# A change to a kernel

A Trainium2 kernel in Tile for eight cores. Each change is traced through the code before it is run; then its result is given, and at the end why.

## The inputs

From the reference program:

~~~python
D_MODEL = 1024
BATCH = 1
SEQ = 512
DEPTH = 2
HEAD_DIM = 64
N_HEADS = D_MODEL // HEAD_DIM
A_KV_HEADS = 4
CMP_BLOCK = 32
CMP_STRIDE = 16
CMP_HIDDEN = 256
SEL_BLOCK = 64
N_SELECT = 16
WINDOW_A = 512
QUERY_BLOCK = 128
B_KV_HEADS = 2
WINDOW_B = 128
N_A_LAYERS = max(1, DEPTH // 2)
D_FF = 2816
CONV_WIDTH = 3
ROPE_THETA = 10000.0
EPS = 1e-6
NEG = -1e30
FORCE = 1e6
A_SPLIT = [N_HEADS * HEAD_DIM] + [A_KV_HEADS * HEAD_DIM] * 6 + [3 * N_HEADS]
A_IN_COLS = sum(A_SPLIT)
kernel_name = 'hybrid_nsa_swa_sink_yoco_convffn'
_drawn_inputs = setup_float32
def setup_float32(seed: int = 0) -> dict:
    key = jax.random.key(0)
    ks = jax.random.split(key, 18)
    d = D_MODEL
    n_a = N_A_LAYERS
    n_b = DEPTH - N_A_LAYERS
    f32 = jnp.float32
    def w(k, shape, fan_in):
        return jax.random.normal(k, shape, f32) * (fan_in ** -0.5)
    def gain(k, shape):
        return 1.0 + 0.02 * jax.random.normal(k, shape, f32)
    return {
        'x': jax.random.normal(ks[0], (BATCH, SEQ, d), f32),
        'norm_attn': gain(ks[1], (DEPTH, d)),
        'norm_ffn': gain(ks[2], (DEPTH, d)),
        'a_w_in': w(ks[3], (n_a, d, A_IN_COLS), d),
        'a_cmp_pos': 0.1 * jax.random.normal(ks[4], (n_a, 2, CMP_BLOCK, HEAD_DIM), f32),
        'a_cmp_w1': w(ks[5], (n_a, 2, CMP_BLOCK * HEAD_DIM, CMP_HIDDEN), CMP_BLOCK * HEAD_DIM),
        'a_cmp_w2': w(ks[6], (n_a, 2, CMP_HIDDEN, HEAD_DIM), CMP_HIDDEN),
        'a_w_out': w(ks[7], (n_a, d, d), d),
        'kv_norm': gain(ks[8], (d,)),
        'b_w_kv': w(ks[9], (d, 2 * B_KV_HEADS * HEAD_DIM), d),
        'b_w_q': w(ks[10], (n_b, d, d), d),
        'b_sinks': jax.random.normal(ks[11], (n_b, N_HEADS), f32),
        'b_w_out': w(ks[12], (n_b, d, d), d),
        'ffn_w_in': w(ks[13], (DEPTH, d, 2 * D_FF), d),
        'ffn_conv_w': w(ks[14], (DEPTH, CONV_WIDTH, 2 * D_FF), CONV_WIDTH),
        'ffn_conv_b': 0.02 * jax.random.normal(ks[15], (DEPTH, 2 * D_FF), f32),
        'ffn_w_out': w(ks[16], (DEPTH, D_FF, d), D_FF),
        'final_norm': gain(ks[17], (d,)),
    }
def setup_float32(seed=0):
    import zlib
    import numpy as np
    out = dict(_drawn_inputs(seed))
    spreads = {}
    factors = {'norm_attn': 7.632,
     'norm_ffn': 2.674,
     'kv_norm': 8.0,
     'b_sinks': 31.344,
     'ffn_conv_b': 2.68,
     'final_norm': 8.248}
    for name, (base, spread) in spreads.items():
        noise = np.random.default_rng([zlib.crc32(name.encode()), seed]).standard_normal(out[name].shape)
        drawn = base * np.exp(spread * noise) if base else spread * noise
        out[name] = jnp.asarray(drawn.astype(out[name].dtype))
    for name, factor in factors.items():
        out[name] = (out[name] * factor).astype(out[name].dtype)
    return out
def setup_inputs():
    return {k: jnp.asarray(v).astype(jnp.bfloat16) for k, v in setup_float32(0).items()}
~~~

## The kernel

This version passes the check below.

~~~python
from contextlib import ExitStack
import numpy as np
import ml_dtypes
import concourse.bass as bass
from concourse import mybir
dt = mybir.dt
ALU = mybir.AluOpType
AF = mybir.ActivationFunctionType
AX = mybir.AxisListType
BF, F16, F32 = dt.bfloat16, dt.float16, dt.float32
P = 128
T = 4
NCH = 2
CT = T // NCH
TK = CT * 16
CW = CT * 128
G8 = [list(range(8))]
NEG = -1e30
EPS = 1e-6
RS = 64.0 / 9.0
MT = [(0, 128), (128, 128), (256, 96)]
def input_shard_spec():
    return {}
def _tables():
    half = 32
    inv = np.float32(10000.0) ** (-np.arange(half, dtype=np.float32) / np.float32(half))
    ang = np.arange(512, dtype=np.float32)[:, None] * inv[None, :]
    cos = np.cos(ang).astype(np.float32).reshape(4, 128, 32).transpose(1, 0, 2)
    sin = np.sin(ang).astype(np.float32).reshape(4, 128, 32).transpose(1, 0, 2)
    sins = np.concatenate([-sin, sin], axis=2)
    cang = (np.arange(32, dtype=np.float32) * 16 + 31)[:, None] * inv[None, :]
    ccos = np.zeros((128, 32), np.float32)
    csin = np.zeros((128, 64), np.float32)
    ccos[:32] = 0.5 * np.cos(cang)
    csin[:32, :32] = -0.5 * np.sin(cang)
    csin[:32, 32:] = 0.5 * np.sin(cang)
    row = (np.arange(128) >= 31).astype(np.float32)[:, None]
    ident = np.eye(128, dtype=np.float32)
    c32 = np.concatenate(
        [cos.reshape(128, 128), sins.reshape(128, 256), ccos, csin, row, ident], axis=1
    )
    q = np.arange(128)[:, None]
    k = np.arange(128)[None, :]
    prev = np.where(k > q, 0.0, NEG)
    cur = np.where(k <= q, 0.0, NEG)
    cm = np.zeros((128, 4, 32))
    for t in range(4):
        e = np.arange(32)[None, :] * 16 + 31
        cm[:, t, :] = np.where(e <= t * 128 + q, 0.0, NEG)
    bfm = np.concatenate([ident, prev, cur, cm.reshape(128, 128)], axis=1).astype(ml_dtypes.bfloat16)
    sel = (np.arange(128)[:, None] % 16 == np.arange(16)[None, :]).astype(np.float16)
    f16m = np.concatenate([ident.astype(np.float16), sel], axis=1)
    c16 = np.concatenate([bfm, f16m.view(ml_dtypes.bfloat16)], axis=1)
    return np.ascontiguousarray(c32), np.ascontiguousarray(c16)
def kernel(tc, ins, outs):
    nc = tc.nc
    V, S, PE, PO, SY = nc.vector, nc.scalar, nc.tensor, nc.gpsimd, nc.sync
    dbg = ins.get("_dbg", {})
    pid = SY.partition_id()
    grp = pid // 2
    grpB = pid // 4
    c32, c16 = _tables()
    c32d = nc.inline_tensor(c32, name="c32")
    c16d = nc.inline_tensor(c16, name="c16")
    with tc.sbuf_pool(name="w", bufs=1) as wp, tc.sbuf_pool(name="a", bufs=1) as ap_, \
            tc.sbuf_pool(name="r", bufs=3) as rp, \
            tc.psum_pool(name="mm", bufs=3) as pmm, tc.psum_pool(name="ps", bufs=3) as pss, \
            tc.psum_pool(name="po", bufs=1) as poo, ExitStack() as es_:
        early = ExitStack()
        ep = early.enter_context(tc.sbuf_pool(name="e", bufs=1))
        def et(shape, d, name):
            return ep.tile(shape, d, name=name)
        def wt(shape, d, name):
            return wp.tile(shape, d, name=name)
        def mm(shape, d=F32, name="mm"):
            return pmm.tile(shape, d, name="mmt", tag="mm")
        def ds(a, n):
            return bass.ds(a, n)
        xs = [et([P, 1024], BF, f"x{t}") for t in range(T)]
        x2 = ins["x"][0]
        wA = et([P, 8, 518], BF, "wA")
        wv3 = ins["a_w_in"][0].rearrange("(k p) c -> p k c", p=P)
        k16 = wt([P, c16.shape[1]], BF, "k16")
        gn = wt([48, P], BF, "gn")
        def ld_wa(i):
            base = [1536, 2048, 1024, 1280, 1792, 2304][i]
            SY.dma_start(out=wA[:, :, 128 + 64 * i:192 + 64 * i], in_=wv3[:, :, ds(grp * 64 + base, 64)])
        wmt = wt([P, 512], BF, "wmt")
        V.memset(wmt[:], 0.0)
        pob = [poo.tile([P, 512], F32, name=f"pob{i}") for i in range(2)]
        def warm(n, rhs=None):
            for i in range(n):
                r_ = wmt[:, 0:128] if rhs is None else rhs
                PE.matmul(pob[0][:, 384:384 + r_.shape[-1]], wmt[:, 0:128], r_, start=True, stop=True)
        pw = mm([P, 512])
        for i in range(8):
            PE.matmul(pw[:], wmt[:, 0:128], wmt[:], start=True, stop=True)
        S.dma_start(out=xs[0][:], in_=x2[0:P, :])
        S.dma_start(out=gn[0:16, :], in_=ins["norm_attn"][:, :].rearrange("l (k p) -> (l k) p", p=P))
        S.dma_start(out=k16[:], in_=c16d[:, :])
        SY.dma_start(out=wA[:, :, 0:128], in_=wv3[:, :, ds(pid * 128, 128)])
        ld_wa(0)
        ld_wa(1)
        S.dma_start(out=xs[1][:], in_=x2[P:2 * P, :])
        S.dma_start(out=gn[16:32, :], in_=ins["norm_ffn"][:, :].rearrange("l (k p) -> (l k) p", p=P))
        S.dma_start(out=gn[32:40, :], in_=ins["kv_norm"][:].rearrange("(k p) -> k p", p=P))
        S.dma_start(out=gn[40:48, :], in_=ins["final_norm"][:].rearrange("(k p) -> k p", p=P))
        for t in (2, 3):
            SY.dma_start(out=xs[t][:], in_=x2[t * P:(t + 1) * P, :])
        k32 = wt([P, c32.shape[1]], F32, "k32")
        SY.dma_start(out=k32[:], in_=c32d[:, :])
        for i in range(2, 6):
            ld_wa(i)
        SY.dma_start(out=wA[:, :, 512:518], in_=wv3[:, :, ds(pid * 6 + 2560, 6)])
        w1 = et([P, 32, 256], BF, "w1")
        for a in range(2):
            SY.dma_start(out=w1[64 * a:64 * a + 64, :, :],
                         in_=ins["a_cmp_w1"][0, a].rearrange("(i d) h -> d i h", d=64))
        posn = wt([32, 2, 64], BF, "posn")
        SY.dma_start(out=posn[:], in_=ins["a_cmp_pos"][0].rearrange("a i d -> i a d"))
        w2 = wt([P, 2, 2, 64], BF, "w2")
        for a in range(2):
            SY.dma_start(out=w2[:, a, :, :], in_=ins["a_cmp_w2"][0, a].rearrange("(h p) d -> p h d", p=P))
        xo = [wt([TK, 1024], BF, f"xo{c}") for c in range(NCH)]
        for t in range(T):
            SY.dma_start(out=xo[t // CT][16 * (t % CT):16 * (t % CT) + 16, :], in_=x2[ds(pid * 16 + t * P, 16), :])
        wo = [wt([P, 8, 1024], BF, "wo0"), None]
        SY.dma_start(out=wo[0][:], in_=ins["a_w_out"][0].rearrange("(k p) c -> p k c", p=P))
        fin = [wt([P, 8, 704], BF, "fin0"), None]
        fout = [wt([P, 3, 1024], BF, "fout0"), None]
        cvn = wt([8, 704], BF, "cvn")
        def load_ffn(l):
            v = ins["ffn_w_in"][l].rearrange("(k p) c -> p k c", p=P)
            for s in range(2):
                SY.dma_start(out=fin[l][:, :, 352 * s:352 * s + 352], in_=v[:, :, ds(pid * 352 + 2816 * s, 352)])
            o = ins["ffn_w_out"][l]
            SY.dma_start(out=fout[l][:, 0:2, :], in_=o[ds(pid * 352, 256), :].rearrange("(k p) c -> p k c", p=P))
            SY.dma_start(out=fout[l][0:96, 2, :], in_=o[ds(pid * 352 + 256, 96), :])
        for l in range(2):
            for s in range(2):
                SY.dma_start(out=cvn[4 * l:4 * l + 3, 352 * s:352 * s + 352],
                             in_=ins["ffn_conv_w"][l][:, ds(pid * 352 + 2816 * s, 352)])
                SY.dma_start(out=cvn[4 * l + 3:4 * l + 4, 352 * s:352 * s + 352],
                             in_=ins["ffn_conv_b"][l:l + 1, ds(pid * 352 + 2816 * s, 352)])
        load_ffn(0)
        wB = wt([P, 8, 256], BF, "wB")
        SY.dma_start(out=wB[:, :, 0:128], in_=ins["b_w_q"][0].rearrange("(k p) c -> p k c", p=P)[:, :, ds(pid * 128, 128)])
        bkv = ins["b_w_kv"][:, :].rearrange("(k p) c -> p k c", p=P)
        for s in range(2):
            SY.dma_start(out=wB[:, :, 128 + 64 * s:192 + 64 * s], in_=bkv[:, :, ds(grpB * 64 + 128 * s, 64)])
        snk = wt([P, 2], BF, "snk")
        SY.dma_start(out=snk[:], in_=ins["b_sinks"][0, ds(pid * 2, 2)].partition_broadcast(P))
        identb = k16[:, 0:128]
        mprev = k16[:, 128:256]
        mcur = k16[:, 256:384]
        mband = k16[:, 128:384]
        def cmask(t):
            return k16[:, 384 + 32 * t:384 + 32 * t + 31]
        ident16 = k16[:, 512:640].bitcast(F16)
        sel = k16[:, 640:656].bitcast(F16)
        cos = k32[:, 0:128].rearrange("p (t d) -> p t d", t=4)
        sins = k32[:, 128:384].rearrange("p (t d) -> p t d", t=4)
        ccos = k32[:, 384:416]
        csin = k32[:, 416:480]
        rowv = k32[:, 480:481]
        identf = k32[:, 481:609]
        ones = wt([P, P], BF, "ones")
        V.memset(ones[:], 1.0 / 1024.0)
        gT = wt([P, 48], F32, "gT")
        pg = mm([P, 48], BF)
        PE.transpose(pg[:, 0:16], gn[0:16, :], identb[0:16, 0:16])
        S.copy(gT[:, 0:16], pg[:, 0:16])
        for k in range(8):
            warm(2, wA[:, k, 0:128])
        cv = wt([P, 6, 8], F32, "cv")
        def conv_params():
            pg = mm([P, 48], BF)
            PE.transpose(pg[:], gn[:], identb[0:48, 0:48])
            S.copy(gT[:, 16:48], pg[:, 16:48])
            for s in range(2):
                for m, (o, n) in enumerate(MT):
                    pc = mm([P, 8], BF)
                    PE.transpose(pc[0:n, :], cvn[0:8, 352 * s + o:352 * s + o + n], identb[0:8, 0:8])
                    if s == 0:
                        S.copy(cv[0:n, m, :], pc[0:n, :])
                    else:
                        S.mul(cv[0:n, 3 + m, :], pc[0:n, :], 0.5)
        def g_ap(i, w):
            return gT[:, 8 * i:8 * i + 8].unsqueeze(2).to_broadcast([P, 8, w])
        def rsqrt(out, x, n):
            y = rp.tile([P, n], F32, name="rsy", tag=f"rsy{n}", bufs=2)
            a = rp.tile([P, n], F32, name="rsa", tag=f"rsa{n}", bufs=2)
            V.tensor_scalar(out=y[:].bitcast(dt.int32), in0=x.bitcast(dt.int32), scalar1=-0.5, scalar2=1597463007.0,
                            op0=ALU.mult, op1=ALU.add)
            V.tensor_tensor(out=a[:], in0=y[:], in1=y[:], op=ALU.mult)
            V.tensor_tensor(out=a[:], in0=a[:], in1=x, op=ALU.mult)
            V.scalar_tensor_tensor(out=a[:], in0=a[:], scalar=-10.0 / 3.0, in1=a[:], op0=ALU.add, op1=ALU.mult)
            V.scalar_tensor_tensor(out=out, in0=a[:], scalar=5.0, in1=y[:], op0=ALU.add, op1=ALU.mult)
        xT = [et([P, 8, P], BF, f"xT{t}") for t in range(T)]
        ssq = wt([P, T], F32, "ssq")
        rstd = wt([P, T], F32, "rstd")
        hrstd = wt([P, T], F32, "hrstd")
        junk = ep.tile([P, 1024], BF, name="junk", tag="junk", bufs=1)
        msq = wt([P, T], F32, "msq")
        whi = et([P, 8, 256], F16, "whi")
        wlo = et([P, 8, 256], F16, "wlo")
        wvv = et([P, 8, 262], F16, "wvv")
        for k in range(8):
            g = gT[:, k:k + 1]
            if k >= 4:
                S.mul(whi[:, k, :], wA[:, k, 0:256], g)
            else:
                V.tensor_scalar(out=whi[:, k, :], in0=wA[:, k, 0:256], scalar1=g, scalar2=None, op0=ALU.mult)
        def x_t(t):
            pt = mm([P, 8, P], BF)
            for k in range(8):
                PE.transpose(pt[:, k, :], xs[t][:, k * P:(k + 1) * P], identb)
            if t == 0:
                S.copy(xT[t][:], pt[:])
            else:
                V.tensor_copy(xT[t][:], pt[:])
            S.activation(junk[:], xs[t][:], AF.Square, accum_out=ssq[:, t:t + 1])
        x_t(0)
        x_t(1)
        for k in range(8):
            V.scalar_tensor_tensor(out=wlo[:, k, :], in0=wA[:, k, 0:256], scalar=gT[:, k:k + 1], in1=whi[:, k, :],
                                   op0=ALU.mult, op1=ALU.subtract)
        x_t(2)
        x_t(3)
        V.tensor_scalar(out=msq[:], in0=ssq[:], scalar1=RS / 1024.0, scalar2=RS * EPS, op0=ALU.mult, op1=ALU.add)
        rsqrt(rstd[:], msq[:], T)
        V.tensor_scalar(out=hrstd[:], in0=rstd[:], scalar1=0.5, scalar2=None, op0=ALU.mult)
        def scale_v():
            for k in range(8):
                V.tensor_scalar(out=wvv[:, k, :], in0=wA[:, k, 256:518], scalar1=gT[:, k:k + 1], scalar2=None, op0=ALU.mult)
        cosr = et([P, T, 32], F32, "cosr")
        sinr = et([P, T, 64], F32, "sinr")
        qA = [wt([P, 2, P], F16, f"qA{t}") for t in range(T)]
        kT = wt([P, 4, 512], F16, "kT")
        vsb = [wt([P, 256], F16, f"vsb{t}") for t in range(T)]
        gates = [wt([P, 6], F32, f"gates{t}") for t in range(T)]
        kv = wt([P, 544], F16, "kv")
        pas = [None] * T
        def proj_qk(ts):
            for t in ts:
                pas[t] = pss.tile([P, 4, 2, 32], F32, name="pas", tag="s") if t < 3 else mm([P, 4, 2, 32])
            for k in range(8):
                for w in (whi, wlo):
                    for t in ts:
                        PE.matmul(pas[t][:], xT[t][:, k, :], w[:, k, :], start=k == 0 and w is whi, stop=k == 7 and w is wlo)
        QK = {}
        def rope_a(t):
            V.tensor_scalar(out=cosr[:, t, :], in0=cos[:, t, :], scalar1=rstd[:, t:t + 1], scalar2=None, op0=ALU.mult)
            V.tensor_scalar(out=sinr[:, t, :], in0=sins[:, t, :], scalar1=rstd[:, t:t + 1], scalar2=None, op0=ALU.mult)
            pa = pas[t]
            t1 = rp.tile([P, 4, 2, 32], F32, name="t1", tag="t1", bufs=2)
            t2 = rp.tile([P, 4, 2, 32], F32, name="t2", tag="t2", bufs=2)
            cb = cosr[:, t, :].unsqueeze(1).unsqueeze(1).to_broadcast([P, 4, 2, 32])
            V.tensor_tensor(out=t1[:], in0=pa[:], in1=cb, op=ALU.mult)
            for hf in range(2):
                V.tensor_tensor(out=t2[:, :, hf, :], in0=pa[:, :, 1 - hf, :],
                                in1=sinr[:, t, 32 * hf:32 * hf + 32].unsqueeze(1).to_broadcast([P, 4, 32]), op=ALU.mult)
            sm = ep.tile([P, 4, 64], F32, name="sm", tag="sm", bufs=2)
            V.tensor_tensor(out=sm[:], in0=t1[:].rearrange("p h s d -> p h (s d)"),
                            in1=t2[:].rearrange("p h s d -> p h (s d)"), op=ALU.add)
            qk = ep.tile([P, 12, 64], F16, name="qk", tag="qk", bufs=2)
            ksb = sm[:, 2:4, :].unsqueeze(2).to_broadcast([P, 2, 2, 64])
            khi = qk[:, 4:8, :].rearrange("p (b u) d -> p b u d", u=2)
            klo = qk[:, 8:12, :].rearrange("p (b u) d -> p b u d", u=2)
            S.copy(qk[:, 0:4:2, :], sm[:, 0:2, :])
            S.copy(khi, ksb)
            PO.tensor_tensor(out=qk[:, 1:4:2, :], in0=sm[:, 0:2, :], in1=qk[:, 0:4:2, :], op=ALU.subtract)
            for u in range(2):
                PO.tensor_tensor(out=klo[:, :, u, :], in0=sm[:, 2:4, :], in1=khi[:, :, u, :], op=ALU.subtract)
            QK[t] = qk
        def rope_t(t):
            qk = QK[t]
            pq = mm([P, 6, P], F16)
            for i in range(6):
                PE.transpose(pq[:, i, :], qk[:, 2 * i:2 * i + 2, :].rearrange("p a d -> p (a d)"), ident16)
            S.mul(qA[t][:], pq[:, 0:2, :], 0.125)
            V.tensor_copy(kT[:, :, t * P:(t + 1) * P], pq[:, 2:6, :])
        def proj_v(t):
            pv = mm([P, 262])
            for k in range(8):
                PE.matmul(pv[:], xT[t][:, k, :], wvv[:, k, :], start=k == 0, stop=k == 7)
            S.mul(vsb[t][:, 0:128], pv[:, 0:128], rstd[:, t:t + 1])
            S.mul(vsb[t][:, 128:256], pv[:, 128:256], rstd[:, t:t + 1])
            th = rp.tile([P, 6], F32, name="gth", tag="gth")
            S.activation(th[:], pv[:, 256:262], AF.Tanh, scale=hrstd[:, t:t + 1])
            V.tensor_scalar(out=gates[t][:], in0=th[:], scalar1=0.5, scalar2=0.5, op0=ALU.mult, op1=ALU.add)
            if t == 0:
                V.tensor_scalar(out=gates[t][:, 0:6:3], in0=gates[t][:, 0:6:3], scalar1=rowv, scalar2=None, op0=ALU.mult)
            pk = mm([P, P], F16)
            PE.transpose(pk[:], vsb[t][:, 0:128], ident16)
            V.tensor_copy(kv[:, t * P:(t + 1) * P], pk[:])
        proj_qk((0, 1))
        proj_qk((2,))
        rope_a(0)
        scale_v()
        rope_a(1)
        for t in range(T):
            proj_v(t)
        rope_t(0)
        rope_t(1)
        hb = wt([P, 4], F32, "hb")
        z = wt([P, 4, 31], F32, "z")
        zz = wt([P, 4, 31], F32, "zz")
        hid = wt([P, 4, 31], F16, "hid")
        vcc = wt([31, 64], F16, "vcc")
        c1 = wt([31, 2, 32], F32, "c1")
        c2 = wt([31, 2, 32], F32, "c2")
        kcd = wt([31, 64], F32, "kcd")
        kcx = wt([31, 4, 64], F16, "kcx")
        kccT = wt([P, 2, 31], F16, "kccT")
        def compress():
            ppos = mm([P, 32], BF)
            PE.transpose(ppos[:], posn[:].rearrange("i a d -> i (a d)"), identb[0:32, 0:32])
            V.tensor_copy(kv[:, 512:544], ppos[:])
            phids = [mm([P, 2, 33]) for _ in range(2)]
            for hf in range(2):
                for i in range(32):
                    for a in range(2):
                        o = 64 * a
                        PE.matmul(phids[a][:, hf, :], w1[o:o + 64, i, hf * P:hf * P + P],
                                  kv[o:o + 64, i:i + 16 * 32 + 1:16], start=i == 0, stop=i == 31)
            CM["phids"] = phids
        CM = {}
        def compress_a():
            phids = CM["phids"]
            for a in range(2):
                V.tensor_copy(hb[:, 2 * a:2 * a + 2], phids[a][:, :, 32])
                V.tensor_tensor(out=z[:, 2 * a:2 * a + 2, :], in0=phids[a][:, :, 0:31],
                                in1=hb[:, 2 * a:2 * a + 2].unsqueeze(2).to_broadcast([P, 2, 31]), op=ALU.add)
            V.tensor_tensor(out=zz[:], in0=z[:], in1=z[:], op=ALU.mult)
            V.tensor_scalar(out=zz[:], in0=zz[:], scalar1=0.044715, scalar2=1.0, op0=ALU.mult, op1=ALU.add)
            V.tensor_tensor(out=zz[:], in0=zz[:], in1=z[:], op=ALU.mult)
            S.activation(zz[:], zz[:], AF.Tanh, scale=0.7978845608028654)
            V.scalar_tensor_tensor(out=hid[:], in0=zz[:], scalar=1.0, in1=z[:], op0=ALU.add, op1=ALU.mult)
        def compress_b():
            pkc = mm([P, 2, 2, 32])
            for a in range(2):
                for hf in range(2):
                    PE.matmul(pkc[0:31, a, :, :], hid[:, 2 * a + hf, :], w2[:, a, hf, :], start=hf == 0, stop=hf == 1)
            S.mul(vcc[:], pkc[0:31, 1, :, :].rearrange("p s d -> p (s d)"), 0.5)
            V.tensor_tensor(out=c1[:], in0=pkc[0:31, 0, :, :], in1=ccos[0:31, :].unsqueeze(1).to_broadcast([31, 2, 32]), op=ALU.mult)
            for hf in range(2):
                V.tensor_tensor(out=c2[:, hf, :], in0=pkc[0:31, 0, 1 - hf, :], in1=csin[0:31, 32 * hf:32 * hf + 32], op=ALU.mult)
            V.tensor_tensor(out=kcd[:], in0=c1[:].rearrange("p s d -> p (s d)"), in1=c2[:].rearrange("p s d -> p (s d)"), op=ALU.add)
            kcb = kcd[:].unsqueeze(1).to_broadcast([31, 2, 64])
            V.tensor_copy(kcx[:, 0:2, :], kcb)
            V.tensor_tensor(out=kcx[:, 2:4, :], in0=kcb, in1=kcx[:, 0:2, :], op=ALU.subtract)
        def compress_c():
            pkt = mm([P, 2, 32], F16)
            for i in range(2):
                PE.transpose(pkt[:, i, 0:31], kcx[:, 2 * i:2 * i + 2, :].rearrange("p a d -> p (a d)"), ident16[0:31, 0:31])
            V.tensor_copy(kccT[:], pkt[:, :, 0:31])
        gB = wt([P, 8, 256], F16, "gB")
        snf = wt([P, 2], F32, "snf")
        nsnk = wt([P, 2], F32, "nsnk")
        def scale_b():
            for k in range(8):
                PO.tensor_scalar(out=gB[:, k, 0:128], in0=wB[:, k, 0:128], scalar1=gT[:, 8 + k:9 + k], scalar2=None, op0=ALU.mult)
                PO.tensor_scalar(out=gB[:, k, 128:256], in0=wB[:, k, 128:256], scalar1=gT[:, 32 + k:33 + k], scalar2=None, op0=ALU.mult)
            PO.tensor_copy(snf[:], snk[:])
            PO.tensor_scalar(out=nsnk[:], in0=snk[:], scalar1=-1.0, scalar2=None, op0=ALU.mult)
        flip = [0]
        def evac(out, in_):
            flip[0] ^= 1
            if flip[0]:
                V.tensor_copy(out, in_)
            else:
                S.copy(out, in_)
        def pv_unit(po, units, vs):
            n = len(units)
            kn = units[0][2]
            pe_ = mm([P, 512], F16)
            for i, (E, o, kn) in enumerate(units):
                PE.transpose(pe_[0:kn, i * P:i * P + P], E[:, o:o + kn], ident16)
            es = rp.tile([P, 512], F16, name="es", tag="es", bufs=3)
            evac(es[0:kn, 0:n * P], pe_[0:kn, 0:n * P])
            for i, (dst, v, st, sp) in enumerate(vs):
                PE.matmul(dst, es[0:kn, i * P:i * P + P], v, start=st, stop=sp)
        osb = [[wt([P, 8, CT, 16], F16, f"osb{l}{c}") for c in range(NCH)] for l in range(2)]
        A = {}
        def scores_a(t):
            nk = (t + 1) * P
            den = rp.tile([P, 2, 3], F32, name="den", tag="den", bufs=4)
            nm = rp.tile([P, 2, 3], F32, name="nm", tag="nm", bufs=4)
            po = pob[t % 2][:, 0:384].rearrange("p (h b d) -> p h b d", h=2, b=3)
            A[t] = (den, nm, po, {})
            per = max(1, 512 // nk)
            units = [(h, br) for br in (1, 2) for h in range(2)]
            for g in range(0, 4, per):
                ps = pss.tile([P, 512], F32, name="psS", tag="s")
                us = units[g:g + per]
                for i, (h, br) in enumerate(us):
                    pp = ps[:, i * nk:(i + 1) * nk]
                    PE.matmul(pp, qA[t][:, h, :], kT[:, br - 1, 0:nk], start=True, stop=False)
                    PE.matmul(pp, qA[t][:, h, :], kT[:, br + 1, 0:nk], start=False, stop=False)
                    PE.matmul(ps[:, (i + 1) * nk - P:(i + 1) * nk], identb, mcur, start=False, stop=True)
                nmu = rp.tile([P, 4], F32, name="nmu", tag="nmu", bufs=6)
                V.tensor_reduce(out=nmu[:, 0:len(us)], in_=ps[:, 0:len(us) * nk].rearrange("p (u k) -> p u k", k=nk),
                                axis=AX.X, op=ALU.max, negate=True)
                for i, (h, br) in enumerate(us):
                    E = rp.tile([P, 512], F16, name="E", tag="E", bufs=8)
                    S.activation(E[:, 0:nk], ps[:, i * nk:(i + 1) * nk], AF.Exp, bias=nmu[:, i:i + 1], accum_out=den[:, h, br:br + 1])
                    A[t][3][h, br] = E
        def pv_a(t):
            den, nm, po, Es = A[t]
            for br in (1, 2):
                for h in range(2):
                    E = Es[h, br]
                    pv_unit(po, [(E, b * P, P) for b in range(t + 1)],
                            [(po[:, h, br, :], vsb[b][:, 64 * (br + 1):64 * (br + 2)], b == 0, b == t) for b in range(t + 1)])
        def cmp_a(t):
            den, nm, po, Es = A[t]
            ps = pss.tile([P, 2, 31], F32, name="psC", tag="s")
            for h in range(2):
                PE.matmul(ps[:, h, :], qA[t][:, h, :], kccT[:, 0, :], start=True, stop=False)
                PE.matmul(ps[:, h, :], qA[t][:, h, :], kccT[:, 1, :], start=False, stop=False)
                PE.matmul(ps[:, h, :], identb, cmask(t), start=False, stop=True)
            V.tensor_reduce(out=nm[:, 0:2, 0], in_=ps[:], axis=AX.X, op=ALU.max, negate=True)
            E = rp.tile([P, 2, 32], F16, name="Ec", tag="Ec", bufs=4)
            for h in range(2):
                S.activation(E[:, h, 0:31], ps[:, h, :], AF.Exp, bias=nm[:, h, 0:1], accum_out=den[:, h, 0:1])
            r = rp.tile([P, 2, 3], F32, name="r", tag="r")
            V.reciprocal(r[:], den[:])
            V.tensor_tensor(out=r[:], in0=r[:], in1=gates[t][:].rearrange("p (h b) -> p h b", b=3), op=ALU.mult)
            pv_unit(po, [(E[:, h, :], 0, 31) for h in range(2)], [(po[:, h, 0, :], vcc[:, :], True, True) for h in range(2)])
            o3 = rp.tile([P, 2, 3, 64], F32, name="o3", tag="o3", bufs=1)
            V.tensor_tensor(out=o3[:], in0=po, in1=r[:].unsqueeze(3).to_broadcast([P, 2, 3, 64]), op=ALU.mult)
            oa = rp.tile([P, 2, 64], F32, name="oa", tag="oa", bufs=2)
            V.tensor_tensor(out=oa[:], in0=o3[:, :, 0, :], in1=o3[:, :, 1, :], op=ALU.add)
            on = rp.tile([P, 2, 64], F16, name="on", tag="on", bufs=2)
            V.tensor_tensor(out=on[:], in0=oa[:], in1=o3[:, :, 2, :], op=ALU.add)
            o_t(0, t, on)
        def o_t(l, t, on):
            pt = mm([P, 8, 16], F16)
            PE.transpose(pt[:].rearrange("p s j -> p (s j)"), on[:].rearrange("p h d -> p (h d)"), ident16)
            S.copy(osb[l][t // CT][:, :, t % CT, :], pt[:])
        def exchange(dst, src, **kw):
            with tc.collective(replica_groups=G8, shared_outs=[dst], sems=1) as cc:
                inc = cc.remote_dma_broadcast_einops(dst, src, remote_sem=cc.sems[0], **kw)
                cc.wait_inc(cc.sems[0], inc, acquire=[dst])
        orv = [[wt([P, 8, TK], F16, f"orv{l}{c}") for c in range(NCH)] for l in range(2)]
        hsb = [wt([P, 8, TK], F32, f"hsb{c}") for c in range(NCH)]
        evy = [wt([P, 8, 8, CT, 16], F16, f"evy{c}") for c in range(NCH)]
        prv = [wt([P, CT, 1024], F16, f"prv{c}") for c in range(NCH)]
        def ex_o(l, c):
            exchange(orv[l][c][:], osb[l][c][:].rearrange("p s t j -> p s (t j)"), rearrange="R p S f -> S p R f")
        def ex_h(c, hn):
            exchange(evy[c][:].rearrange("p r k t j -> p r (k t j)"), hn[:].rearrange("p k f -> p (k f)"), repeat="R p f -> S p R f")
        def normed(hsrc, gi):
            sq = rp.tile([P, 8, TK], BF, name="sq", tag="sq", bufs=2)
            S.activation(sq[:], hsrc, AF.Square)
            pz = mm([P, TK])
            for k in range(8):
                PE.matmul(pz[:], ones[:], sq[:, k, :], start=k == 0, stop=k == 7)
            rs = rp.tile([P, TK], F32, name="rs", tag="rs", bufs=2)
            ms = rp.tile([P, TK], F32, name="ms", tag="ms", bufs=2)
            V.tensor_scalar(out=ms[:], in0=pz[:], scalar1=EPS, scalar2=RS, op0=ALU.add, op1=ALU.mult)
            rsqrt(rs[:], ms[:], TK)
            hg = hsrc
            if gi is not None:
                hgt = rp.tile([P, 8, TK], F32, name="hg", tag="hg", bufs=2)
                V.tensor_tensor(out=hgt[:], in0=hsrc, in1=g_ap(gi, TK), op=ALU.mult)
                hg = hgt[:]
            return hg, rs[:].unsqueeze(1).to_broadcast([P, 8, TK])
        def norm_send(c, hsrc, gi):
            hg, rb = normed(hsrc, gi)
            hn = rp.tile([P, 8, TK], F16, name="hn", tag="hn", bufs=2)
            V.tensor_tensor(out=hn[:], in0=hg, in1=rb, op=ALU.mult)
            ex_h(c, hn)
        def out_proj(l, c):
            ph = mm([P, 8, TK])
            for d in range(8):
                for r_ in range(8):
                    PE.matmul(ph[:, d, :], wo[l][:, r_, d * P:(d + 1) * P], orv[l][c][:, r_, :],
                              start=r_ == 0, stop=l == 1 and r_ == 7)
                if l == 0:
                    PE.matmul(ph[:, d, :], xo[c][:, d * P:(d + 1) * P], identb[0:TK, 0:TK], start=False, stop=True)
            if l == 0:
                S.copy(hsb[c][:], ph[:])
            else:
                V.tensor_tensor(out=hsb[c][:], in0=ph[:], in1=hsb[c][:], op=ALU.add)
            norm_send(c, hsb[c][:], 2 + l)
        u16 = [wt([P, 514], F16, f"u{m}") for m in range(6)]
        for m in range(6):
            PO.memset(u16[m][:, 0:2], 0.0)
        ACTS = {}
        def ffn_in(l, c, ms=(0, 1, 2)):
            acts = ACTS.setdefault((l, c), [])
            for m in ms:
                o, n = MT[m]
                cc = []
                for s in range(2):
                    mi = 3 * s + m
                    pu = mm([P, CT, 8, 16])
                    for k in range(8):
                        PE.matmul(pu[0:n], fin[l][:, k, 352 * s + o:352 * s + o + n],
                                  evy[c][:, :, k, :, :].rearrange("p r t j -> p t r j"), start=k == 0, stop=k == 7)
                    pf = pu[0:n].rearrange("p t r j -> p (t r j)")
                    u = u16[mi]
                    S.copy(u[0:n, 2 + c * CW:2 + (c + 1) * CW], pf)
                    def cw(i):
                        return cv[0:n, mi, 4 * l + i:4 * l + i + 1]
                    t0 = rp.tile([P, CW], F32, name="t0", tag="t0", bufs=4)
                    S.activation(t0[0:n], pf, AF.Identity, bias=cw(3), scale=cw(2))
                    V.scalar_tensor_tensor(out=t0[0:n], in0=u[0:n, 1 + c * CW:1 + (c + 1) * CW], scalar=cw(1), in1=t0[0:n],
                                           op0=ALU.mult, op1=ALU.add)
                    co = rp.tile([P, CW], F16, name="co", tag="co", bufs=3)
                    V.scalar_tensor_tensor(out=co[0:n], in0=u[0:n, c * CW:(c + 1) * CW], scalar=cw(0), in1=t0[0:n],
                                           op0=ALU.mult, op1=ALU.add)
                    cc.append(co)
                th = rp.tile([P, CW], F16, name="th", tag="th", bufs=2)
                S.activation(th[0:n], cc[0][0:n], AF.Tanh, scale=0.5)
                sg = rp.tile([P, CW], F16, name="sg", tag="sg", bufs=2)
                V.scalar_tensor_tensor(out=sg[0:n], in0=th[0:n], scalar=1.0, in1=cc[0][0:n], op0=ALU.add, op1=ALU.mult)
                act = rp.tile([P, CW], F16, name=f"act{m}", tag=f"act{m}", bufs=2)
                V.tensor_tensor(out=act[0:n], in0=sg[0:n], in1=cc[1][0:n], op=ALU.mult)
                acts.append(act)
        def ffn_out(l, c):
            acts = ACTS[l, c]
            part = rp.tile([P, CT, 1024], F16, name="part", tag="part", bufs=2)
            for tt in range(CT):
                for hf in range(2):
                    pp = pss.tile([P, 512], F32, name="pp", tag="s")
                    for m, (o, n) in enumerate(MT):
                        PE.matmul(pp[:], acts[m][0:n, tt * P:(tt + 1) * P], fout[l][0:n, m, hf * 512:hf * 512 + 512],
                                  start=m == 0, stop=m == 2)
                    evac(part[:, tt, hf * 512:hf * 512 + 512], pp[:])
            exchange(prv[c][:], part[:], rearrange="R (S j) t d -> S (R j) t d")
        def reduce_h(c):
            ph = mm([P, 8, CT, 16])
            for d in range(8):
                for tt in range(CT):
                    PE.matmul(ph[:, d, tt, :], prv[c][:, tt, d * P:(d + 1) * P], sel, start=True, stop=True)
            V.tensor_tensor(out=hsb[c][:], in0=ph[:].rearrange("p k t j -> p k (t j)"), in1=hsb[c][:], op=ALU.add)
        qTB = [wt([P, P], F16, f"qTB{t}") for t in range(T)]
        kTB = wt([P, 512], F16, "kTB")
        vB = [wt([P, 64], F16, f"vB{t}") for t in range(T)]
        def proj_b(c):
            for tt in range(CT):
                t = c * CT + tt
                pb = mm([P, 4, 2, 32])
                ht = rp.tile([P, 8, 8, 16], F16, name="ht", tag="ht", bufs=2)
                V.tensor_copy(ht[:], evy[c][:, :, :, tt, :].rearrange("p r k j -> p k r j"))
                for k in range(8):
                    PE.matmul(pb[:], ht[:, k, :, :].rearrange("p r j -> p (r j)"), gB[:, k, :], start=k == 0, stop=k == 7)
                t1 = rp.tile([P, 4, 2, 32], F32, name="t1", tag="t1", bufs=2)
                t2 = rp.tile([P, 4, 2, 32], F32, name="t2", tag="t2", bufs=2)
                V.tensor_tensor(out=t1[:, 0:3], in0=pb[:, 0:3],
                                in1=cos[:, t, :].unsqueeze(1).unsqueeze(1).to_broadcast([P, 3, 2, 32]), op=ALU.mult)
                for hf in range(2):
                    V.tensor_tensor(out=t2[:, 0:3, hf, :], in0=pb[:, 0:3, 1 - hf, :],
                                    in1=sins[:, t, 32 * hf:32 * hf + 32].unsqueeze(1).to_broadcast([P, 3, 32]), op=ALU.mult)
                S.copy(vB[t][:], pb[:, 3, :, :].rearrange("p s d -> p (s d)"))
                qk = rp.tile([P, 4, 64], F16, name="qkB", tag="qkB")
                a1 = t1[:].rearrange("p h s d -> p h (s d)")
                a2 = t2[:].rearrange("p h s d -> p h (s d)")
                V.tensor_tensor(out=qk[:, 0:3, :], in0=a1[:, 0:3, :], in1=a2[:, 0:3, :], op=ALU.add)
                V.tensor_copy(qk[:, 3, :], qk[:, 2, :])
                pq = mm([P, 2, P], F16)
                for i in range(2):
                    PE.transpose(pq[:, i, :], qk[:, 2 * i:2 * i + 2, :].rearrange("p a d -> p (a d)"), ident16)
                S.mul(qTB[t][:], pq[:, 0, :], 0.125)
                V.tensor_copy(kTB[:, t * P:(t + 1) * P], pq[:, 1, :])
        def attn_b(t):
            den = rp.tile([P, 2], F32, name="denB", tag="denB")
            nm = rp.tile([P, 2], F32, name="nmB", tag="nmB")
            es = rp.tile([P, 2], F32, name="esB", tag="esB")
            blocks = [t - 1, t] if t else [0]
            n = len(blocks) * P
            pl, Es = [], []
            for h in range(2):
                hs = slice(64 * h, 64 * h + 64)
                ps = pss.tile([P, 512], F32, name="psS", tag="s")
                PE.matmul(ps[:, 0:n], qTB[t][hs, :], kTB[hs, blocks[0] * P:(t + 1) * P], start=True, stop=False)
                PE.matmul(ps[:, 0:n], identb, mband if t else mcur, start=False, stop=True)
                V.tensor_reduce(out=nm[:, h:h + 1], in_=ps[:, 0:n], axis=AX.X, op=ALU.max, negate=True)
                V.tensor_tensor(out=nm[:, h:h + 1], in0=nm[:, h:h + 1], in1=nsnk[:, h:h + 1], op=ALU.min)
                E = rp.tile([P, 512], F16, name="E", tag="E", bufs=8)
                S.activation(E[:, 0:n], ps[:, 0:n], AF.Exp, bias=nm[:, h:h + 1], accum_out=den[:, h:h + 1])
                S.activation(es[:, h:h + 1], snf[:, h:h + 1], AF.Exp, bias=nm[:, h:h + 1])
                Es.append(E)
            V.tensor_tensor(out=den[:], in0=den[:], in1=es[:], op=ALU.add)
            r = rp.tile([P, 2], F32, name="rB", tag="rB")
            V.reciprocal(r[:], den[:])
            po = pob[t % 2][:, 0:128].rearrange("p (h d) -> p h d", h=2)
            nb = len(blocks)
            units = [(Es[h], i * P, P) for h in range(2) for i in range(nb)]
            pv_unit(po, units, [(po[:, h, :], vB[b][:], i == 0, i == nb - 1) for h in range(2) for i, b in enumerate(blocks)])
            on = rp.tile([P, 2, 64], F16, name="on", tag="on", bufs=2)
            V.tensor_tensor(out=on[:], in0=po, in1=r[:].unsqueeze(2).to_broadcast([P, 2, 64]), op=ALU.mult)
            o_t(1, t, on)
        def final(c):
            hg, rb = normed(hsb[c][:], 5)
            ho = rp.tile([P, 8, TK], F32, name="ho", tag="ho", bufs=2)
            V.tensor_tensor(out=ho[:], in0=hg, in1=rb, op=ALU.mult)
            fn = lp.tile([16, CT, 1024], BF, name="fn", tag="fn", bufs=2)
            for tt in range(CT):
                for hf in range(2):
                    pf = mm([16, 512])
                    for d in range(4):
                        PE.transpose(pf[:, d * P:(d + 1) * P], ho[:, 4 * hf + d, tt * 16:tt * 16 + 16], identf)
                    evac(fn[:, tt, hf * 512:hf * 512 + 512], pf[:])
            exchange(fo[c][:], fn[:], repeat="R j t d -> S (R j) t d")
            SY.dma_start(out=outs[0][0].rearrange("(t p) d -> p t d", p=P)[:, c * CT:(c + 1) * CT, :], in_=fo[c][:])
        def gate(dst, src):
            V.tensor_copy(dst, src)
        compress()
        scores_a(0)
        scores_a(1)
        compress_a()
        proj_qk((3,))
        rope_a(2)
        pv_a(0)
        rope_t(2)
        compress_b()
        rope_a(3)
        pv_a(1)
        compress_c()
        scores_a(2)
        rope_t(3)
        early.close()
        lp = es_.enter_context(tc.sbuf_pool(name="l", bufs=1, reuse_waits="tile"))
        wo[1] = lp.tile([P, 8, 1024], BF, name="wo1")
        fin[1] = lp.tile([P, 8, 704], BF, name="fin1")
        fout[1] = lp.tile([P, 3, 1024], BF, name="fout1")
        fo = [lp.tile([P, CT, 1024], BF, name=f"fo{c}") for c in range(NCH)]
        cmp_a(0)
        cmp_a(1)
        ex_o(0, 0)
        pv_a(2)
        scores_a(3)
        cmp_a(2)
        conv_params()
        out_proj(0, 0)
        pv_a(3)
        cmp_a(3)
        ex_o(0, 1)
        ffn_in(0, 0, (0, 1))
        out_proj(0, 1)
        ffn_in(0, 0, (2,))
        ffn_out(0, 0)
        scale_b()
        gate(wo[1][:, 0, 0:1], evy[0][:, 0, 0, 0, 0:1])
        SY.dma_start(out=wo[1][:], in_=ins["b_w_out"][0].rearrange("(k p) c -> p k c", p=P))
        gate(fin[1][:, 0, 0:1], evy[1][:, 0, 0, 0, 0:1])
        gate(fin[1][:, 0, 352:353], evy[1][:, 0, 0, 0, 0:1])
        gate(fout[1][:, 0, 0:1], evy[1][:, 0, 0, 0, 0:1])
        gate(fout[1][:, 2, 0:1], evy[1][:, 0, 0, 0, 0:1])
        load_ffn(1)
        ffn_in(0, 1, (0, 1))
        reduce_h(0)
        norm_send(0, hsb[0][:], None)
        ffn_in(0, 1, (2,))
        ffn_out(0, 1)
        proj_b(0)
        attn_b(0)
        attn_b(1)
        reduce_h(1)
        norm_send(1, hsb[1][:], None)
        ex_o(1, 0)
        out_proj(1, 0)
        proj_b(1)
        attn_b(2)
        attn_b(3)
        ex_o(1, 1)
        ffn_in(1, 0, (0, 1))
        out_proj(1, 1)
        ffn_in(1, 0, (2,))
        ffn_out(1, 0)
        ffn_in(1, 1, (0, 1))
        reduce_h(0)
        ffn_in(1, 1, (2,))
        ffn_out(1, 1)
        final(0)
        reduce_h(1)
        final(1)
~~~

## The check

Each version is built for the chip and then run in the instruction-level simulator with its race detector on. The run must end, and the outputs must be finite and agree with the reference within bounds. A version can fail by a data race, a semaphore race, a deadlock, NaN or inf, wrong values, a read of memory that it has not written, or a refusal by the build. The simulator fills memory that was never written with NaN and refuses most reads of bytes that still belong to an earlier tile. Tile gives a tile its slot at its first write; tiles of one tag take their slots in the order in which the code first writes them, while other ready work may be reordered; a deadlock over slots is found when the kernel is built.

## Change 1, to the kernel above

~~~diff
--- before.py
+++ after.py
@@ -177,14 +177,14 @@
             pg = mm([P, 48], BF)
             PE.transpose(pg[:], gn[:], identb[0:48, 0:48])
             S.copy(gT[:, 16:48], pg[:, 16:48])
+            pc = mm([P, 6, 8], BF)
             for s in range(2):
                 for m, (o, n) in enumerate(MT):
-                    pc = mm([P, 8], BF)
-                    PE.transpose(pc[0:n, :], cvn[0:8, 352 * s + o:352 * s + o + n], identb[0:8, 0:8])
-                    if s == 0:
-                        S.copy(cv[0:n, m, :], pc[0:n, :])
-                    else:
-                        S.mul(cv[0:n, 3 + m, :], pc[0:n, :], 0.5)
+                    PE.transpose(pc[0:n, 3 * s + m, :], cvn[0:8, 352 * s + o:352 * s + o + n], identb[0:8, 0:8])
+            S.copy(cv[:, 0:2, :], pc[:, 0:2, :])
+            S.copy(cv[0:96, 2, :], pc[0:96, 2, :])
+            S.mul(cv[:, 3:5, :], pc[:, 3:5, :], 0.5)
+            S.mul(cv[0:96, 5, :], pc[0:96, 5, :], 0.5)
         def g_ap(i, w):
             return gT[:, 8 * i:8 * i + 8].unsqueeze(2).to_broadcast([P, 8, w])
         def rsqrt(out, x, n):
@@ -596,15 +596,14 @@
             o_t(1, t, on)
         def final(c):
             hg, rb = normed(hsb[c][:], 5)
-            ho = rp.tile([P, 8, TK], F32, name="ho", tag="ho", bufs=2)
+            ho = rp.tile([P, 8, TK], BF, name="ho", tag="ho", bufs=2)
             V.tensor_tensor(out=ho[:], in0=hg, in1=rb, op=ALU.mult)
             fn = lp.tile([16, CT, 1024], BF, name="fn", tag="fn", bufs=2)
             for tt in range(CT):
-                for hf in range(2):
-                    pf = mm([16, 512])
-                    for d in range(4):
-                        PE.transpose(pf[:, d * P:(d + 1) * P], ho[:, 4 * hf + d, tt * 16:tt * 16 + 16], identf)
-                    evac(fn[:, tt, hf * 512:hf * 512 + 512], pf[:])
+                pf = mm([16, 1024], BF)
+                for d in range(8):
+                    PE.transpose(pf[:, d * P:(d + 1) * P], ho[:, d, tt * 16:tt * 16 + 16], identb)
+                evac(fn[:, tt, :], pf[:])
             exchange(fo[c][:], fn[:], repeat="R j t d -> S (R j) t d")
             SY.dma_start(out=outs[0][0].rearrange("(t p) d -> p t d", p=P)[:, c * CT:(c + 1) * CT, :], in_=fo[c][:])
         def gate(dst, src):
@@ -629,29 +628,31 @@
         fin[1] = lp.tile([P, 8, 704], BF, name="fin1")
         fout[1] = lp.tile([P, 3, 1024], BF, name="fout1")
         fo = [lp.tile([P, CT, 1024], BF, name=f"fo{c}") for c in range(NCH)]
+        def gate(dst, src):
+            V.tensor_copy(dst, src)
+        SY.dma_start(out=wo[1][:], in_=ins["b_w_out"][0].rearrange("(k p) c -> p k c", p=P))
         cmp_a(0)
         cmp_a(1)
         ex_o(0, 0)
         pv_a(2)
         scores_a(3)
         cmp_a(2)
-        conv_params()
         out_proj(0, 0)
+        g = orv[0][0][:, 0, 0:1]
+        gate(fin[1][:, 0, 0:1], g)
+        gate(fin[1][:, 0, 352:353], g)
+        gate(fout[1][:, 0, 0:1], g)
+        gate(fout[1][:, 2, 0:1], g)
+        load_ffn(1)
         pv_a(3)
         cmp_a(3)
         ex_o(0, 1)
+        conv_params()
         ffn_in(0, 0, (0, 1))
         out_proj(0, 1)
         ffn_in(0, 0, (2,))
         ffn_out(0, 0)
         scale_b()
-        gate(wo[1][:, 0, 0:1], evy[0][:, 0, 0, 0, 0:1])
-        SY.dma_start(out=wo[1][:], in_=ins["b_w_out"][0].rearrange("(k p) c -> p k c", p=P))
-        gate(fin[1][:, 0, 0:1], evy[1][:, 0, 0, 0, 0:1])
-        gate(fin[1][:, 0, 352:353], evy[1][:, 0, 0, 0, 0:1])
-        gate(fout[1][:, 0, 0:1], evy[1][:, 0, 0, 0, 0:1])
-        gate(fout[1][:, 2, 0:1], evy[1][:, 0, 0, 0, 0:1])
-        load_ffn(1)
         ffn_in(0, 1, (0, 1))
         reduce_h(0)
         norm_send(0, hsb[0][:], None)
@@ -659,13 +660,13 @@
         ffn_out(0, 1)
         proj_b(0)
         attn_b(0)
-        attn_b(1)
         reduce_h(1)
         norm_send(1, hsb[1][:], None)
+        attn_b(1)
         ex_o(1, 0)
-        out_proj(1, 0)
         proj_b(1)
         attn_b(2)
+        out_proj(1, 0)
         attn_b(3)
         ex_o(1, 1)
         ffn_in(1, 0, (0, 1))
~~~

### Trace

1. The diff, hunk by hunk.
- `conv_params`: six `pc` tiles of `[P, 8]` BF become one `[P, 6, 8]` tile on tag `mm`. Four evacuations into `cv` replace six.
- `final`: `ho` becomes BF. `pf` becomes `[16, 1024]` BF on tag `mm`, with eight transposes against `identb` and one `evac` per `tt`.
- After `early.close()`: a second `def gate`, and an ungated load of `wo[1]`.
- Main sequence: `conv_params()` moves from before `out_proj(0, 0)` to after `ex_o(0, 1)`. The gates on `fin[1]` and `fout[1]` now read `orv[0][0]`, and `load_ffn(1)` runs earlier.
- The old gates and loads after `scale_b()` are removed.
- Layer B: `attn_b(1)` moves behind `norm_send(1, ...)`, and `out_proj(1, 0)` moves between `attn_b(2)` and `attn_b(3)`.

2. `pc` in `conv_params`. One partition takes 6 * 8 * 2 = 96 bytes, inside one 2048-byte bank. Transpose i writes 8 elements at byte 16 * i, so every pair fills an aligned 4-byte word. Does the clearing of written-bits by a later transpose damage an earlier result? The Trainium skill's PSUM page states that such a transpose overwrites and never accumulates, and that only bits are cleared, not data. The five earlier results stay.

3. Do the evacuations read unwritten parts of `pc`? Indices 0, 1, 3 and 4 have n = 128, and `pc[:, 0:2, :]` and `pc[:, 3:5, :]` read exactly those. Indices 2 and 5 have n = 96 and are read at `0:96`. `cv[96:128, 2]` stays unwritten, but `cw(i)` slices `cv[0:n, mi, ...]`, so it is not read. The merged form holds.

4. `final`. `pf` takes 1024 * 2 = 2048 bytes, exactly one bank. Transpose d = 0 writes columns 0 to 127, d = 3 writes 384 to 511, and d = 7 writes 896 to 1023. Input `ho[:, d, tt*16:tt*16+16]` is 128 by 16 in BF, `identb` is BF, and the output is 16 by 128 in BF, so dtypes match. `fn` was already BF, so rounding to BF one step earlier adds nothing material. `evac` reads all 1024 written columns.

5. The position of `conv_params()`. Besides `cv`, it holds `S.copy(gT[:, 16:48], pg[:, 16:48])`. Who else writes those columns? The start writes only `S.copy(gT[:, 0:16], pg[:, 0:16])`. So columns 16 to 47 have one writer, inside `conv_params`.

6. Who reads columns 16 to 47, and when?
- `ffn_in` reads `cv`; its first call is `ffn_in(0, 0, (0, 1))`, right after the new `conv_params()`. That order is sound.
- `scale_b` reads `gT[:, 32 + k:33 + k]` after `ffn_out(0, 0)`, also later.
- `out_proj(l, c)` ends in `norm_send(c, hsb[c][:], 2 + l)`. With l = 0 and c = 0 this is `gi = 2`.
- `normed` then runs `V.tensor_tensor(out=hgt[:], in0=hsrc, in1=g_ap(gi, TK), op=ALU.mult)`, and `g_ap(2, 32)` is `gT[:, 16:24]` broadcast.

7. The new call order is `cmp_a(2)`, `out_proj(0, 0)`, gates, `load_ffn(1)`, `pv_a(3)`, `cmp_a(3)`, `ex_o(0, 1)`, `conv_params()`. Could scheduling put the copy ahead of the read? Tile records dependencies in the order in which the code issues them. The read in `out_proj(0, 0)` is recorded first and the ScalarE copy second, so the copy must wait for the read. Reordering of ready work cannot reverse this.

8. Do the bytes of `gT[:, 16:24]` hold anything valid at that read? `gT` is a fresh `wt` tile in a pool of one buffer, and only columns 0 to 15 have been written. Columns 16 to 23 were never written, so they hold the NaN fill. Multiplying gives NaN throughout `hgt`, then in `hn`, and `ex_h(0, hn)` broadcasts it to all eight cores. Every core executes the same sequence, so the event does not depend on timing. In the code before the change, `conv_params()` stood directly before `out_proj(0, 0)` and filled the columns.

9. `out_proj(0, 1)` also uses `gi = 2`, but it comes after `conv_params()`; its gains are written. Only chunk 0 of layer 0 is hit directly.

10. The loads into pool `l`. `wo[1]` is first written by the DMA itself. The pool was opened with `reuse_waits="tile"` after `early.close()`, so Tile orders that write behind the users of the old bytes. The gates write single columns of `fin[1]` and `fout[1]` before the DMAs overwrite them, and each DMA waits on its gate as a write after a write. Their source `orv[0][0][:, 0, 0:1]` was acquired in `ex_o(0, 0)`, which precedes. VectorE already waits for that exchange's data through `out_proj(0, 0)`, so the gates add no circular wait.

11. The second `def gate` has the same body and precedes its calls.

12. Layer B. `norm_send(1, ...)` overwrites `evy[1]`. Its last readers are the `ffn_in(0, 1)` matmuls, whose results every core had to send before `reduce_h(1)` could complete. `proj_b(1)` still follows it. `out_proj(1, 0)` overwrites `evy[0]` after `proj_b(0)`, and the peers' `ex_o(1, 0)` data depend on their own `proj_b(0)`. `osb[1][0]` is filled by `attn_b(0)` and `attn_b(1)` before `ex_o(1, 0)`. No fault shows here.

13. Ranking. The certain fault is the read of `gT[:, 16:24]` in `out_proj(0, 0)` ahead of its only writer. It should be met early in layer 0, before `final` or the layer B moves matter. NaN downstream would be its consequence; the primary event is a read of never-written memory. The forecast is a failure of that kind, with NaN as the alternative label.

Verdict before the run: it reads memory that it has not written, or goes out of bounds (chance of passing: 3 in 100).

### Result

The version read memory that it had not written, or went out of bounds.

~~~text
concourse.bass_interp.WorkerFailure: Worker process crashed during simulation: 1 (exit code 1), 2 (exit code 1), 3 (exit code 1), 4 (exit code 1), 5 (exit code 1), 6 (exit code 1), 7 (exit code 1), 8 (exit code 1)
Worker 1 raised RuntimeError: Attempt to read data for sbuf tensor gT_195 (id: 27) accessed memory that's uninitialized
(The other workers' errors are in this exception's `raised`, and on stderr.)
~~~

## Trying a fix

Step 8 found it: the message's uninitialized sbuf tensor gT_195 is gT, whose columns 16 to 23 out_proj(0, 0) reads before the moved conv_params() fills them. The gain copy must precede that call; split out, it leaves the convolution setup at its new place.

~~~diff
--- before.py
+++ after.py
@@ -174,8 +174,9 @@
             warm(2, wA[:, k, 0:128])
         cv = wt([P, 6, 8], F32, "cv")
-        def conv_params():
+        def gain_params():
             pg = mm([P, 48], BF)
             PE.transpose(pg[:], gn[:], identb[0:48, 0:48])
             S.copy(gT[:, 16:48], pg[:, 16:48])
+        def conv_params():
             pc = mm([P, 6, 8], BF)
             for s in range(2):
@@ -638,4 +639,5 @@
         scores_a(3)
         cmp_a(2)
+        gain_params()
         out_proj(0, 0)
         g = orv[0][0][:, 0, 0:1]
~~~

The copy of gT columns 16 to 47 now precedes every reader: both layer 0 out_proj calls, scale_b and the final norm. cv is still filled before the first ffn_in. No tile is added, and pg and pc keep one bank each. What remains open is what the crash hid: the earlier loads into pool l, the merged BF transposes and the layer B order. The exchanges keep their sequence, so a second fault seems unlikely. Chance of passing: 88 in 100.

The patched version passed the check.

The pass confirms that the order of the gain copy was the fault; nothing ran on a chip. The patch cures it and gives up only the later place of the gain copy, while the `cv` setup stays late. Moving all of `conv_params()` ahead would also put the copy before the read. The forecast's "every reader: both layer 0 out_proj calls, scale_b and the final norm" leaves out layer 1's `out_proj` calls, which read columns 24 to 31. No other hunk was tested alone.

## Why change 1 failed

A read must be issued after the write that fills its bytes: Tile orders recorded accesses by the code's order and cannot bring a later writer forward. The rule comes from the code. In the passing kernel the call of `conv_params()` directly before `out_proj(0, 0)` protected the gains. A chip would be harmed too: by the code's order it would scale chunk 0 by whatever bytes lay there.

The trace in hindsight. Steps 5 to 7 and the first half of step 8, up to the columns never written, decided it. Recounted: 8 * 2 = 16 gives columns 16 to 23, and TK = 2 * 16 = 32. Step 8 goes wrong for this run in "then in `hn`, and `ex_h(0, hn)` broadcasts it to all eight cores": the simulator refused the read itself and all eight workers stopped, so no NaN spread is shown. Step 6's list of readers is short: `out_proj` in layer 1 uses gi = 3 and `final` uses gi = 5, both after the copy. The failing run settled little about steps 2, 3, 4, 10, 11 and 12. The patched version keeps the merged `pc`, the BF `pf`, the early loads and the layer B moves, and its pass agrees with those steps for all of them together.

To carry over. When a setup function is moved later, list every buffer range that it writes, not just the one it is named for, and find the first reader of each range. Here `conv_params` also filled norm gains in `gT` that `out_proj(0, 0)` reads.
